# A change to a kernel

A Trainium2 kernel in raw Bass. Each change is traced through the code before it is run; then its result is given, and at the end why.

## The inputs

From the reference program:

~~~python
D_MODEL = 1024
BATCH = 1
SEQ = 1024
DEPTH = 1
RET_HEADS = 8
RET_QK = 64
RET_V = 64
RET_WIDTH = RET_HEADS * RET_V
DIFF_HEADS = 4
DIFF_QK = 64
DIFF_V = 2 * DIFF_QK
DIFF_WIDTH = DIFF_HEADS * DIFF_V
MIX_WIDTH = RET_WIDTH + DIFF_WIDTH
W_RQ = RET_HEADS * RET_QK
W_RK = RET_HEADS * RET_QK
W_RV = RET_WIDTH
W_RG = RET_WIDTH
W_DQ = DIFF_HEADS * 2 * DIFF_QK
W_DK = DIFF_HEADS * 2 * DIFF_QK
W_DV = DIFF_WIDTH
IN_WIDTH = W_RQ + W_RK + W_RV + W_RG + W_DQ + W_DK + W_DV
IN_SPLITS = (W_RQ, W_RQ + W_RK, W_RQ + W_RK + W_RV, W_RQ + W_RK + W_RV + W_RG,
             W_RQ + W_RK + W_RV + W_RG + W_DQ, W_RQ + W_RK + W_RV + W_RG + W_DQ + W_DK)
CHUNK = 128
Q_BLOCK = 128
ROPE_BASE = 10000.0
SUBLN_EPS = 1e-5
LN_EPS = 1e-5
N_EXPERTS = 16
N_GROUPS = 4
EXPERTS_PER_GROUP = N_EXPERTS // N_GROUPS
TOP_K = 2
D_EXPERT = 512
ALPHA = (2 * DEPTH) ** 0.25
BETA = (8 * DEPTH) ** -0.25
N_MOD = 6
kernel_name = 'hybrid_retention_diffattn_moe_deepnorm_adaln'
~~~

The reference program's inputs, by name, type and shape:

~~~text
x: float32 [1, 1024, 1024]
c: float32 [1, 1024]
w_ada: float32 [1, 1024, 6144]
b_ada: float32 [1, 6144]
w_in: float32 [1, 1024, 3584]
w_out: float32 [1, 1024, 1024]
lambda_q1: float32 [1, 64]
lambda_k1: float32 [1, 64]
lambda_q2: float32 [1, 64]
lambda_k2: float32 [1, 64]
diff_subln: float32 [1, 128]
ln_mix_g: float32 [1, 1024]
ln_mix_b: float32 [1, 1024]
ln_ffn_g: float32 [1, 1024]
ln_ffn_b: float32 [1, 1024]
router_w: float32 [1024, 16]
router_b: float32 [16]
w_gate: float32 [1, 16, 1024, 512]
w_up: float32 [1, 16, 1024, 512]
w_down: float32 [1, 16, 512, 1024]
~~~

## The kernel

This version passes the check below. Parts that the changes do not touch are left out, as marked.

~~~python
import math
from contextlib import ExitStack
import concourse.bass as bass
from concourse import mybir
P = 128
D = 1024
S = 1024
NT = S // P
KC = D // P
H = 512
RET_H, DH = 8, 64
PAIRS = RET_H // 2
DIFF_H = 4
# ... lines 14 to 24 left out
QUARTERS = 4
LAMBDA_INIT = 0.8 - 0.6 * math.exp(0.0)
CONST_PARTS = [("ident", P), ("causal", P), ("neg_mask", P), ("before", P), ("cos", NT * 32), ("sin", NT * 32),
               ("v_decay", RET_H), ("q_decay", RET_H), ("chunk_decay", PAIRS), ("lower", EPG * EPG), ("steps", NT - 1)]
CONST_AT = {}
_at = 0
for _n, _w in CONST_PARTS:
# ... lines 32 to 47 stand in the diff
    ALU, ACT, AX = mybir.AluOpType, mybir.ActivationFunctionType, mybir.AxisListType
    z_rows = nc.dram_tensor("z_rows", (S, D), f32)
    slot_ids = nc.dram_tensor("slot_ids", (IDX_TILES * P, 1), i32)
    x1_rows = nc.dram_tensor("x1_rows", (S, D), f32)
    y_rows = nc.dram_tensor("y_rows", (MAX_TILES * P, D), f32)
    w_ada_v = w_ada[0].rearrange("(p k) n -> p k n", k=KC)
# ... lines 54 to 57 left out
    with ExitStack() as ctx:
        def sb(name, shape, dt=f32):
            return ctx.enter_context(nc.sbuf_tensor(name, shape, dt))
        def sem(name):
            return ctx.enter_context(nc.semaphore(name))
        start_of = {}
        def region(name, shape):
# ... lines 65 to 71 stand in the diff
        M = region("region_m", [P, 8192])
# ... lines 73 to 78 stand in the diff
        down_w = [f32r_in(f"down_{n}", "region_a", at, 4096) for n, at in (("hi", 0), ("lo", 4096))]
        hg_parts = [f32r_in(f"hg_{n}", "region_c", at, D) for n, at in (("hi", 2048), ("lo", 3072))]
        heT_parts = [f32r_in(f"heT_{n}", "region_c", at, DE) for n, at in (("hi", 5120), ("lo", 5632))]
        raw = [ring[0][:].rearrange("p k n -> p (k n)"), V[:]]
# ... lines 83 to 88 stand in the diff
        small = sb("small", [P, 224])
        ts_i = sb("ts_i", [1, NE + 1], i32)
        def const(name):
            a, b = CONST_AT[name]
            return cst[:, a:b]
# ... lines 94 to 100 stand in the diff
        xn = B[:].rearrange("p (t d) -> p t d", t=NT)
        rqT = B[:, 0:4096].rearrange("p (c s) -> p c s", c=PAIRS)
# ... lines 103 to 115 stand in the diff
        he = C[:, 4608:5120]
        yb = C[:, 6144:7168]
        idx_all = C[:, 7168:7168 + IDX_TILES].bitcast(i32)
        idx_cur = C[:, 7232:7233].bitcast(i32)
        tok_i = C[:, 7240:7240 + NT].bitcast(i32)
        rt = C[:, 4736:7168]
# ... lines 122 to 137 stand in the diff
            return small[:, a:a + n]
        eps_c = cols(0, 1)
        cond = cols(1, KC)
        craw = cols(9, KC)
# ... lines 142 to 158 left out
        subg = sb("subg", [P, P])
        slot_i = sb("slot_i", [P, 2, NT], i32)
        id_at = sb("id_at", [P, 2, NT], i32)
        id_low = small[:, 190:190 + 2 * NT].bitcast(i32).rearrange("p (j t) -> p j t", j=2)
        psum = ctx.enter_context(nc.psum_tensor("psum", [P, 8, H], f32))
        def bank(i):
# ... lines 165 to 171 stand in the diff
        r_off = rt[:, 1792:1792 + (NT + 1) * NE]
# ... lines 173 to 179 stand in the diff
            sem("ada_summed"), sem("mod_done"), sem("mod_stored"), sem("var_ready"))
        std_ready, xn_ready, turned, hT_act = (
            sem("std_ready"), sem("xn_ready"), sem("turned"), sem("hT_act"))
        hT_dve, proj_done, rot_ready, rotT_done = (
            sem("hT_dve"), sem("proj_done"), sem("rot_ready"), sem("rotT_done"))
# ... lines 185 to 190 left out
        a_ready, aT_done, aT_stored, av_done = (
            sem("a_ready"), sem("aT_done"), sem("aT_stored"), sem("av_done"))
        ssq_ready, rms_std, ln_in, mix_ready = (
            sem("ssq_ready"), sem("rms_std"), sem("ln_in"), sem("mix_ready"))
        mixT_done, mixT_stored, o_done, o_free = (
            sem("mixT_done"), sem("mixT_stored"), sem("o_done"), sem("o_free"))
# ... lines 197 to 200 left out
        z_ready, zT_done, h2_act, h2_dve = (
            sem("z_ready"), sem("zT_done"), sem("h2_act"), sem("h2_dve"))
# ... lines 203 to 208 left out
        starts_ready, gathered, xgT_done, hg_stored = (
            sem("starts_ready"), sem("gathered"), sem("xgT_done"), sem("hg_stored"))
# ... lines 211 to 225 left out
        proj_free = [sem(f"proj_free{i}") for i in range(2)]
# ... lines 227 to 229 left out
        z_out = [sem(f"z_out{i}") for i in range(2)]
        raw_in = [[sem(f"raw_in{i}_{k}") for k in range(QUARTERS)] for i in range(2)]
# ... lines 232 to 238 left out
        block = ctx.enter_context(nc.Block())
        he_half = (slice(0, DE // 2), slice(DE // 2, DE))
        def quarter(k):
            return slice(k * 1024, (k + 1) * 1024)
# ... lines 243 to 249 left out
        def bc(ap, shape, at):
            for d in at:
# ... lines 252 to 254 left out
            if count > 0:
                engine.wait_ge(semaphore, count)
# ... lines 257 to 277 stand in the diff
                for k in range(QUARTERS):
                    if after:
                        sp.wait_ge(lo_ready, after(k))
                    dst = raw[parity][:, quarter(k)].rearrange("p (k n) -> p k n", k=chunks)
                    sp.dma_start(dst, src[:, k * chunks:(k + 1) * chunks]).then_inc(raw_in[parity][k], 16)
            sp.wait_ge(mod_done, len(ADA_ORDER))
            load_raw(0, 0, 0)
            sp.wait_ge(x1_out, 16 * NT)
            sp.wait_ge(x1_ready, NT)
            sp.wait_ge(o_done, NT)
            sp.wait_ge(logits_done, NT)
# ... lines 289 to 294 left out
            def store_y(g):
                sp.wait_ge(y_stored, g + 2)
                sp.dma_start(y_rows.ap()[bass.ds(g * P, P), :], yb).then_inc(y_out, 16)
            sp.wait_ge(starts_ready, 1)
            sp.sem_inc(y_out, 16)
            with sp.Fori(0, NE // 2) as i:
                for q in range(2):
# ... lines 302 to 305 left out
                    else:
                        with sp.If(i < NE // 2 - 1):
                            load_next(i, q)
                        with sp.If(i > NE // 2 - 2):
                            sp.wait_ge(y_done, first + 1)
                            sp.dma_start(x1_end, x1_rows.ap().rearrange("(t p) d -> p t d", p=P)).then_inc(x1_in, 16)
# ... lines 312 to 315 left out
            for t in range(NT):
                sp.wait_ge(biased, t + 1)
                sp.dma_start(out_v[:, t], fin[:, t % YBUF]).then_inc(out_done[t % YBUF], 16)
            for b in range(YBUF):
                sp.wait_ge(out_done[b], 16 * NT // YBUF)
        @block.gpsimd
        def _(pool):
            pool.dma_start(craw, c.rearrange("o (p k) -> (o p) k", k=KC)).then_inc(small_in, 16)
            pool.dma_start(cst[:], consts).then_inc(consts_in, 16)
            pool.dma_start(b12[:], b_ada[0].rearrange("(b n) -> b n", n=H)).then_inc(small_in, 16)
# ... lines 326 to 332 left out
            for g in range(NE, MAX_TILES):
                pool.dma_start(y_rows.ap()[g * P:(g + 1) * P, :], g2b[:]).then_inc(y_zeroed, 16)
# ... lines 335 to 342 stand in the diff
            for t in range(NT):
                pool.wait_ge(un_ready, t + 1)
# ... lines 345 to 364 left out
            def gather(g):
                pool.wait_ge(xgT_done, g + 1)
                pool.tensor_copy(idx_cur, idx_all[:, bass.ds(g, 1)]).then_inc(idx_ready, 1)
                pool.wait_ge(idx_ready, g + 1)
                pool.sem_inc(passed, 1)
                pool.indirect_dma_start(xg, None, z_rows.ap(),
                                        bass.IndirectOffsetOnAxis(ap=idx_cur, axis=0)).then_inc(gathered, 16)
                pool.wait_ge(gathered, g * 16 + 16)
            with pool.Fori(0, total + 1) as g:
                gather(g)
            pool.wait_ge(lo_ready, 3 * NE * QUARTERS)
            pool.dma_start(ln_g, ffn_g[0].partition_broadcast(P)).then_inc(ffn_in, 16)
            pool.dma_start(ln_b, ffn_b[0].partition_broadcast(P)).then_inc(ffn_in, 16)
            pool.wait_ge(y_out, total * 16 + 16)
            pool.sem_inc(passed, 1)
# ... lines 380 to 396 left out
        def _(act):
            for t in range(NT):
                act.dma_start(xn[:, t], x_v[:, t]).then_inc(x_in[t], 16)
            act.wait_ge(small_in, 144)
            nc.scalar.activation(cond, craw, ACT.Silu).then_inc(cond_ready, 1)
            act.wait_ge(lam_sums, 1)
            nc.scalar.activation(lam4[:, 2:4], lam4[:, 0:2], ACT.Exp).then_inc(lam_exp, 1)
            for t in range(NT):
# ... lines 405 to 407 left out
                act.wait_ge(xn_inv, t + 1)
# ... lines 409 to 422 stand in the diff
                                     ).then_inc(rotT_stored, 1)
# ... lines 424 to 436 stand in the diff
                    rows = slice(q * DH, (q + 1) * DH)
                    last = nc.scalar.activation(dqT[q][rows, j // 2, (j % 2) * H:(j % 2 + 1) * H], bank(g % 2)[rows, :],
                                                ACT.Copy, scale=DH ** -0.5)
                last.then_inc(proj_free[g % 2], 1)
            for j in range(NT):
                from_projection(6 * NT + j, dkT[:, j // 2, (j % 2) * H:(j % 2 + 1) * H])
# ... lines 443 to 450 left out
            def store_turned(i):
                act.wait_ge(aT_done, i + 1)
                if i >= 2:
                    act.wait_ge(av_done, i - 1)
# ... lines 455 to 464 left out
            def store_mixT(t):
                act.wait_ge(mixT_done, t + 1)
                if t >= 2:
                    act.wait_ge(o_done, t - 1)
                nc.scalar.activation(mixT[t % 2], bank2(0).rearrange("p (k n) -> p k n", k=KC), ACT.Copy
                                     ).then_inc(mixT_stored, 1)
# ... lines 471 to 476 stand in the diff
                    wait_nonzero(act, ovar, t)
                    act.dma_start(xr[:, (t + 1) % 2], x_v[:, t + 1]).then_inc(xr_in[(t + 1) % 2], 16)
# ... lines 479 to 483 left out
            def renormed(t):
# ... lines 485 to 488 left out
                if t >= 2:
                    act.wait_ge(z_out[b], 16 * (t // 2))
                    act.wait_ge(zT_done, t - 1)
# ... lines 492 to 494 left out
                nc.scalar.activation(x1[:, t], x1[:, t], ACT.Copy, scale=ALPHA).then_inc(x1_scaled, 1)
                act.dma_start(z_rows.ap()[t * P:(t + 1) * P, :], z[:, b]).then_inc(z_out[b], 16)
                act.wait_ge(x1_scaled, t + 1)
                act.dma_start(x1_rows.ap()[t * P:(t + 1) * P, :], x1[:, t]).then_inc(x1_out, 16)
            def modulated(t):
                act.wait_ge(zT_done, t + 1)
# ... lines 501 to 505 left out
            def split_hi(dst, parity, loaded, quarters=range(QUARTERS)):
                for k in quarters:
                    act.wait_ge(raw_in[parity][k], loaded)
                    nc.scalar.activation(dst[:, quarter(k)], raw[parity][:, quarter(k)], ACT.Copy).then_inc(hi_ready, 1)
# ... lines 510 to 523 left out
            def modulate_gathered(g):
# ... lines 525 to 530 left out
                nc.scalar.activation(hg_parts[0][:], hgf, ACT.Copy).then_inc(hg_hi_ready, 1)
            def expert_tile(g, first=None, i=None, q=None):
# ... lines 533 to 538 left out
                nc.scalar.activation(sg, bank(0), ACT.Silu).then_inc(silu_done, 1)
# ... lines 540 to 557 left out
                            split_next_gate()
# ... lines 559 to 564 stand in the diff
                for q in range(2):
# ... lines 566 to 571 left out
            def weigh(t):
                y1 = ygath[:, t % YBUF, 1]
                act.wait_ge(y_in[t % YBUF][1], 16 * (t // YBUF + 1))
                nc.scalar.activation(y1, y1, ACT.Copy, scale=gates[:, 1, t:t + 1]).then_inc(y1_scaled, 1)
# ... lines 576 to 588 left out
        def _(dve):
            steps = [0]
            def link(ins):
                steps[0] += 1
                ins.then_inc(dve_step, 1)
                dve.wait_ge(dve_step, steps[0])
            def mark(ins):
                steps[0] += 1
                ins.then_inc(dve_step, 1)
            def wait_marks():
                dve.wait_ge(dve_step, steps[0])
# ... lines 600 to 612 left out
            for i in range(2):
                link(nc.vector.tensor_tensor(lamv[:, 2 * i, :], lamv[:, 2 * i, :], lamv[:, 2 * i + 1, :], ALU.mult))
                ins = nc.vector.tensor_reduce(lam4[:, i:i + 1], lamv[:, 2 * i, :], AX.X, ALU.add)
                if i == 0:
                    mark(ins)
            ins.then_inc(lam_sums, 1)
            mark(nc.vector.tensor_scalar(subg[:], subg[:], 1.0 - LAMBDA_INIT, None, ALU.mult))
            dve.wait_ge(lam_exp, 1)
            link(nc.vector.tensor_tensor(nlam, lam4[:, 3:4], lam4[:, 2:3], ALU.subtract))
# ... lines 622 to 630 stand in the diff
                                                         in1=w[:, 0, :], op0=ALU.mult, op1=ALU.add)
                    if k < KC - 1:
                        link(ins)
                ins.then_inc(ada_summed, 1)
            def mod_store(b):
                dve.wait_ge(mod_done, ADA_ORDER.index(b) + 1)
                vec, half = b // 2, b % 2
                if vec in (2, 5):
                    dst = (g1b if vec == 2 else g2b[:, :])[:, half * H:(half + 1) * H]
                    nc.vector.tensor_copy(dst, mod_bank(b)).then_inc(mod_stored, 1)
                else:
                    at, one = {0: (0, 0.0), 1: (1, 1.0), 3: (2, 0.0), 4: (3, 1.0)}[vec]
                    nc.vector.tensor_scalar(modcol[:, at, half * 4:half * 4 + 4], mod_bank(b)[:, 0:4], one, None,
                                            ALU.add).then_inc(mod_stored, 1)
            for m in range(4):
# ... lines 646 to 649 left out
                for t in (2 * m, 2 * m + 1):
# ... lines 651 to 653 left out
                    invert(l_std[:, t % 2:t % 2 + 1], aggr[:, t % 2], l_rstd[:, t % 2:t % 2 + 1], l_nb[:, t % 2:t % 2 + 1],
# ... lines 655 to 670 stand in the diff
                tb = t2.rearrange("p (h a d) -> p h a d", h=RET_H, a=2)
# ... lines 672 to 674 left out
                mark(nc.vector.tensor_tensor(ta, v, bc(cos_t[:, t], [P, RET_H, 2, 32], (1, 1)), ALU.mult))
                mark(nc.vector.tensor_tensor(tb[:, :, 0], v[:, :, 1], sin_b, ALU.mult))
                nc.vector.tensor_tensor(tb[:, :, 1], v[:, :, 0], sin_b, ALU.mult).then_inc(proj_free[i % 2], 1)
                wait_marks()
                dve.wait_ge(proj_free[i % 2], i // 2 + 1)
                if 2 <= i < NT:
                    dve.wait_ge(rotT_done, i - 1)
# ... lines 682 to 700 stand in the diff
                dve.wait_ge(rs_done, n + 1)
                wait_nonzero(dve, ro_done, n)
                mark(nc.vector.tensor_tensor(pm[:, 0], bank(3).rearrange("p (c n) -> p c n", c=PAIRS),
# ... lines 704 to 711 stand in the diff
                xc = t2.rearrange("p (h d) -> p h d", h=RET_H)
                sq = qrot[:, 0].rearrange("p (h d) -> p h d", h=RET_H)
                wait_marks()
                for r in range(2):
                    ins = nc.vector.tensor_tensor(o[:, :, r], bank(5 + r)[:, 0:PAIRS * DH].rearrange("p (c d) -> p c d", c=PAIRS),
# ... lines 717 to 719 left out
                ins.then_inc(ro_free, 1)
# ... lines 721 to 733 left out
                link(nc.vector.tensor_tensor(xc, oh, bc(hsum, [P, RET_H, DH], (2,)), ALU.subtract))
                link(nc.vector.tensor_tensor(sq, xc, xc, ALU.mult))
                nc.vector.tensor_reduce(hvar, sq, AX.X, ALU.add).then_inc(rvar_ready, 1)
# ... lines 737 to 751 stand in the diff
                    nc.vector.tensor_reduce(negmax[:, i % 2, q:q + 1], bank2(2 * q)[:, 0:keys(i // DIFF_H)], AX.X, ALU.max,
                                            negate=True).then_inc(max_ready, 1)
            def combine(i):
                b, qb, h = i % 2, i // DIFF_H, i % DIFF_H
# ... lines 756 to 764 left out
            def heads_out(qb):
                dve.wait_ge(av_done, DIFF_H * (qb + 1))
                o = dif_out[:, qb].rearrange("p (h e) -> p h e", h=DIFF_H)
                nc.vector.tensor_tensor(o, bank(6).rearrange("p (h e) -> p h e", h=DIFF_H),
                                        bc(r1[:, qb % 2], [P, DIFF_H, P], (2,)), ALU.mult).then_inc(av_free, 1)
# ... lines 770 to 774 left out
            for i in range(NT * DIFF_H):
                if i % DIFF_H == 1 and i > 1:
                    heads_out(i // DIFF_H - 1)
                combine(i)
# ... lines 779 to 787 stand in the diff
            def mix(t):
                o = dif_out[:, t].rearrange("p (h e) -> p h e", h=DIFF_H)
                link(nc.vector.tensor_tensor(o, o, bc(ssq[:, t * DIFF_H:(t + 1) * DIFF_H], [P, DIFF_H, P], (2,)), ALU.mult))
                nc.vector.tensor_tensor(o, o, bc(subg[:], [P, DIFF_H, P], (1,)), ALU.mult).then_inc(mix_ready, 1)
            def mixed(t):
                b = t % 2
                dve.wait_ge(o_done, t + 1)
                nc.vector.tensor_tensor(u[:, b], bank2(2), g1b, ALU.mult).then_inc(o_free, 1)
# ... lines 796 to 808 left out
            def modulated(t):
                dve.wait_ge(zT_done, t + 1)
# ... lines 811 to 815 left out
            def split_lo(parts, parity, count):
                for k in range(QUARTERS) if callable(count) else [count]:
                    dve.wait_ge(hi_ready, count(k) if callable(count) else k + 1)
                    nc.vector.tensor_tensor(parts[1][:, quarter(k)], raw[parity][:, quarter(k)],
                                            parts[0][:, quarter(k)].bitcast(f32), ALU.subtract).then_inc(lo_ready, 1)
            mix(0)
            mix(1)
            for t in range(NT + 2):
# ... lines 824 to 830 left out
                    mixed(t)
# ... lines 832 to 839 stand in the diff
            nc.vector.tensor_tensor(te(r_exp), te(r_exp), bc(r_row, [P, NT, NE], (2,)), ALU.subtract).then_inc(lmax_ready, 1)
# ... lines 841 to 938 left out
            for buffer_free, halves in ((he_ready, 2), (heT_stored, 2), (y_stored, 1)):
                dve.sem_inc(buffer_free, halves)
# ... lines 941 to 974 left out
        def _(pe):
            mm, tr = nc.tensor.matmul, nc.tensor.transpose
            def modulation(b):
                m = ADA_ORDER.index(b)
                vec = b // 2
# ... lines 980 to 986 stand in the diff
                else:
                    for q in range(4):
                        mm(out_b[:, q:q + 1], w[:, 0, q * P:(q + 1) * P], ones[:, 0:1], start=True, stop=False)
                        last = mm(out_b[:, q:q + 1], b12[:, q * P:(q + 1) * P], ident[0:12, b:b + 1],
                                  start=False, stop=True)
                last.then_inc(mod_done, 1)
# ... lines 993 to 995 left out
            pe.wait_ge(cond_ready, 1)
# ... lines 997 to 1027 stand in the diff
                if i >= 2:
                    pe.wait_ge(rotT_stored, i - 1)
                src = qrot[:, i % 2] if i < NT else rk[:, i - NT]
# ... lines 1031 to 1049 stand in the diff
                wait_nonzero(pe, rp_ready, n)
                here = slice(n * P, (n + 1) * P)
                for p in range(PAIRS):
                    for r in range(2):
                        rows = slice(r * DH, (r + 1) * DH)
# ... lines 1055 to 1062 stand in the diff
                if n >= 1:
                    wait_nonzero(pe, state_ready, n)
                for p in range(PAIRS):
                    for r in range(2):
# ... lines 1067 to 1070 left out
                        if n > 0:
                            last = mm(o, rqT[rows, p, here], state[rows, p], start=False, stop=True)
                last.then_inc(ro_done, 1)
                if n < NT - 1:
                    for p in range(PAIRS):
# ... lines 1076 to 1091 stand in the diff
            def scores(i, q):
                qb, h = i // DIFF_H, i % DIFF_H
                wait_nonzero(pe, exp_done[q], i)
                for a in range(0, keys(qb), H):
                    n = min(H, keys(qb) - a)
# ... lines 1097 to 1108 left out
            def times_v(i):
# ... lines 1110 to 1116 left out
                last.then_inc(av_done, 1)
            for i in range(NT * DIFF_H + 2):
                if i >= 2:
                    turn_probs(i - 2)
                if i < NT * DIFF_H:
                    scores(i, 0)
                if i >= 2:
                    times_v(i - 2)
# ... lines 1125 to 1131 stand in the diff
                for k in range(KC):
                    src = ret_out if k < 4 else dif_out
# ... lines 1134 to 1147 stand in the diff
                pe.wait_ge(z_ready, t + 1)
                wait_nonzero(pe, h2_act, t)
                wait_nonzero(pe, h2_dve, t)
                for k in range(KC):
                    last = tr(bank(4 + k // 4)[:, (k % 4) * P:(k % 4 + 1) * P], z[:, t % 2, k * P:(k + 1) * P], ident)
                last.then_inc(zT_done, 1)
# ... lines 1154 to 1159 left out
            pe.wait_ge(exp_done[0], NT * DIFF_H)
            pe.wait_ge(exp_done[1], NT * DIFF_H)
            pe.wait_ge(mod_stored, len(ADA_ORDER))
# ... lines 1163 to 1176 left out
            mm(bank(1)[:, 0:NT * NE], ones[:], r_mask, start=True, stop=True).then_inc(count_done, 1)
# ... lines 1178 to 1181 left out
            def rows_times(out_bank, right, before_step):
                for k in range(KC):
                    before_step(k)
                    here, cols_k = slice(k * P, (k + 1) * P), slice(k * H, (k + 1) * H)
# ... lines 1186 to 1189 left out
            def expert_tile(g, q, first=None, i=None):
# ... lines 1191 to 1208 left out
                if first is not None:
                    pe.wait_ge(lo_ready, split_count(i, q, 2, QUARTERS))
# ... lines 1211 to 1227 left out
            for buffer_free in (xgT_done, up_done, y_done):
                pe.sem_inc(buffer_free, 1)
            pe.sem_inc(heT_done, 2)
# ... lines 1231 to 1280 left out
~~~

## The check

Each version is built for the chip and then run in the instruction-level simulator with its race detector on. The run must end, and the outputs must be finite and agree with the reference within bounds. A version can fail by a data race, a semaphore race, a deadlock, NaN or inf, wrong values, a read of memory that it has not written, or a refusal by the build. The simulator fills memory that was never written with NaN and refuses most reads of bytes that still belong to an earlier tile.

## Change 1, to the kernel above

~~~diff
--- before.py
+++ after.py
@@ -32,16 +32,18 @@
     CONST_AT[_n] = (_at, _at + _w)
     _at += _w
 CONST_W = _at
-RING = 3
 RQ, RK, RV, RG, DQ, DK, DV = range(7)
 BLOCKS = [("ada", 0), ("ada", 1), ("ada", 2), ("ada", 3), ("in", RQ), ("in", RK), ("ada", 6), ("in", RV), ("ada", 7),
-          ("in", RG), ("ada", 8), ("in", DV), ("ada", 9), ("in", DQ), ("ada", 4), ("in", DK), ("ada", 5), ("ada", 10),
-          ("ada", 11), ("out", 0), ("out", 1)]
+          ("in", RG), ("ada", 8), ("in", DV), ("ada", 9), ("in", DQ), ("ada", 10), ("in", DK), ("ada", 11), ("ada", 4),
+          ("ada", 5), ("out", 0), ("out", 1)]
+PLACES = 5
+PLACE = {("ada", 1): 1, ("ada", 2): 2, ("ada", 3): 3, ("in", RQ): 4, ("out", 0): 1, ("out", 1): 2}
 ADA_ORDER = [b for k, b in BLOCKS if k == "ada"]
 PROJ_ORDER = [b for k, b in BLOCKS if k == "in"]
-def slot_use(kind, b):
-    n = BLOCKS.index((kind, b))
-    return n % RING, n // RING + 1
+def place_use(kind, b):
+    place = PLACE.get((kind, b), 0)
+    before = BLOCKS[:BLOCKS.index((kind, b)) + 1]
+    return place, sum(PLACE.get(x, 0) == place for x in before)
 def build(nc, x, c, w_ada, b_ada, w_in, w_out, lq1, lk1, lq2, lk2, subln, mix_g, mix_b, ffn_g, ffn_b, router_w,
           router_b, w_gate, w_up, w_down, consts, token_ids, out):
     f32, f32r, i32 = mybir.dt.float32, mybir.dt.float32r, mybir.dt.int32
@@ -65,7 +67,7 @@
             t = sb(name, shape)
             start_of[name] = nc.sbuf_base - 4 * math.prod(shape[1:])
             return t
-        ring = [region(f"ring{i}", [P, KC, H]) for i in range(RING)]
+        ring = [region(f"ring{i}", [P, KC, H]) for i in range(3)]
         A = region("region_a", [P, 8192])
         B = region("region_b", [P, 8192])
         C = region("region_c", [P, 8192])
@@ -73,6 +75,9 @@
         V = region("region_v", [P, 4096])
         def f32r_in(name, where, at, n):
             return nc.alloc_sbuf_tensor_at(name, [P, n], f32r, offset=start_of[where] + 4 * at)
+        hT_hi = f32r_in("hT_hi", "region_a", 0, 8192)
+        hT_lo = [f32r_in("hT_lo0", "region_m", 0, 4096), f32r_in("hT_lo1", "region_v", 0, 4096)]
+        in_w = [f32r_in("in_hi", "ring1", 0, 4096), f32r_in("in_lo", "ring2", 0, 4096)]
         gate_w = [[f32r_in(f"gate{q}_{n}", w, at, 4096) for n, at in (("hi", a0), ("lo", a1))]
                   for q, (w, a0, a1) in enumerate((("region_b", 0, 4096), ("ring1", 0, 4096)))]
         up_w = [f32r_in(f"up_{n}", "region_m", at, 4096) for n, at in (("hi", 0), ("lo", 4096))]
@@ -83,6 +88,7 @@
         cst = sb("cst", [P, CONST_W])
         ones = sb("ones", [P, P])
         g2b = sb("g2b", [P, D])
+        rg_even = sb("rg_even", [P, H])
         b12 = sb("b12", [12, H])
         modcol = sb("modcol", [P, 4, KC])
         rw = sb("rw", [P, KC, NE])
@@ -94,7 +100,6 @@
         ident = const("ident")
         cos_t = const("cos").rearrange("p (t a) -> p t a", t=NT)
         sin_t = const("sin").rearrange("p (t a) -> p t a", t=NT)
-        hT = A[:].rearrange("p (k s) -> p k s", k=KC)
         probs = A[:, 0:4096].rearrange("p (b c n) -> p b c n", b=2, c=2)
         aT = A[:, 4096:6144].rearrange("p (b n) -> p b n", b=2)
         x1 = A[:].rearrange("p (t d) -> p t d", t=NT)
@@ -103,13 +108,16 @@
         rkT = B[:, 4096:8192].rearrange("p (c s) -> p c s", c=PAIRS)
         dkT = rkT
         rk = C[:, 0:4096].rearrange("p (t n) -> p t n", t=NT)
+        ret_out = rk
+        hTf = C[:, 0:2048].rearrange("p (b n) -> p b n", b=2)
         vs = C[:, 4096:8192].rearrange("p (t n) -> p t n", t=NT)
-        g1b = C[:, 0:1024]
-        dqT = [rqT, C[:, 1024:5120].rearrange("p (c s) -> p c s", c=DIFF_H)]
-        xr = C[:, 1024:3072].rearrange("p (b d) -> p b d", b=2)
-        u = C[:, 3072:5120].rearrange("p (b d) -> p b d", b=2)
-        z = C[:, 5120:7168].rearrange("p (b d) -> p b d", b=2)
-        mixT = [a.rearrange("p (k n) -> p k n", k=KC) for a in (C[:, 7168:8192], V[:, 3072:4096])]
+        dv = vs
+        g1b = A[:, 7168:8192]
+        xr = C[:, 4096:6144].rearrange("p (b d) -> p b d", b=2)
+        u = C[:, 6144:8192].rearrange("p (b d) -> p b d", b=2)
+        z = M[:, 4096:6144].rearrange("p (b d) -> p b d", b=2)
+        mixT = [a.rearrange("p (k n) -> p k n", k=KC) for a in (M[:, 6144:7168], V[:, 3072:4096])]
+        places = [r[:] for r in ring] + [C[:, at:at + 4096].rearrange("p (k n) -> p k n", k=KC) for at in (0, 4096)]
         xg = C[:, 0:1024]
         hgf = C[:, 1024:2048]
         sg = C[:, 4096:4608]
@@ -122,16 +130,16 @@
         x1_end = B[:].rearrange("p (t d) -> p t d", t=NT)
         ygath = M[:].rearrange("p (b j d) -> p b j d", b=YBUF, j=2)
         fin = A[:, 0:4096].rearrange("p (b d) -> p b d", b=YBUF)
-        ret_out = M[:, 0:4096].rearrange("p (t n) -> p t n", t=NT)
-        dif_out = M[:, 4096:8192].rearrange("p (t n) -> p t n", t=NT)
+        dif_out = M[:, 0:4096].rearrange("p (t n) -> p t n", t=NT)
+        dqT = [rqT, M[:, 4096:8192].rearrange("p (c s) -> p c s", c=DIFF_H)]
         t1 = M[:, 4096:4608]
         t2 = M[:, 4608:5120]
         qrot = M[:, 5120:6144].rearrange("p (b n) -> p b n", b=2)
+        rgs = [rg_even[:], qrot[:, 1]]
         pm = M[:, 6144:7168].rearrange("p (r c n) -> p r c n", r=2, c=PAIRS)
         state = M[:, 7168:7424].rearrange("p (c e) -> p c e", c=PAIRS)
         state_new = M[:, 7424:7680].rearrange("p (c e) -> p c e", c=PAIRS)
         lamv = M[:, 7680:7936].rearrange("p (v n) -> p v n", v=4)
-        dv = V[:].rearrange("p (t n) -> p t n", t=NT)
         ln_g, ln_b = V[:, 0:1024], V[:, 1024:2048]
         h2T = V[:, 2048:3072].rearrange("p (k n) -> p k n", k=KC)
         def cols(a, n):
@@ -165,7 +173,7 @@
             return psum[:, i, :]
         def bank2(i):
             return psum[:, i:i + 2, :].rearrange("p b n -> p (b n)")
-        sqt = C[:, 7168:7680]
+        sqt = V[:, 2048:2560]
         r_exp, r_prob = rt[:, 0:128], rt[:, 128:256]
         r_gt, r_eq = rt[:, 256:768], rt[:, 768:1280]
         r_rank, r_mask, r_tmp, r_tot = rt[:, 1280:1408], rt[:, 1408:1536], rt[:, 1536:1664], rt[:, 1664:1792]
@@ -173,7 +181,9 @@
         r_group, r_grank = rt[:, 1952:1984], rt[:, 1984:2016]
         r_row, r_lo, r_hi = rt[:, 2016:2024], rt[:, 2024:2032], rt[:, 2032:2040]
         r_tiles, r_start = rt[:, 2048:2064], rt[:, 2064:2081]
-        slot_loaded = [sem(f"slot_loaded{i}") for i in range(RING)]
+        place_loaded = [sem(f"place_loaded{i}") for i in range(PLACES)]
+        in_hi, in_lo, in_used = sem("in_hi"), sem("in_lo"), sem("in_used")
+        hT_hi_ready, hT_stored, ret_stored = sem("hT_hi_ready"), sem("hT_stored"), sem("ret_stored")
         consts_in, small_in, cond_ready, ones_ready = (
             sem("consts_in"), sem("small_in"), sem("cond_ready"), sem("ones_ready"))
         ada_summed, mod_done, mod_stored, var_ready = (
@@ -257,21 +267,25 @@
         def keys(qb):
             return (qb + 1) * P
         def mod_bank(b):
-            return bank(2 if b in (0, 1, 2, 3, 6, 7, 8, 9, 4) else 7)
-        def used_up(kind, b):
-            if kind == "ada":
-                return mod_done, ADA_ORDER.index(b) + 1
-            if kind == "in":
-                return proj_done, NT * (PROJ_ORDER.index(b) + 1)
-            return o_done, NT
+            return bank(7 if b in (4, 5) else 2)
+        def place_free(kind, b):
+            if kind == "out":
+                return proj_done, NT * len(PROJ_ORDER)
+            before = [x for x in BLOCKS[:BLOCKS.index((kind, b))] if PLACE.get(x, 0) == PLACE.get((kind, b), 0)]
+            if not before:
+                return None
+            k0, b0 = before[-1]
+            if k0 == "ada":
+                return mod_done, ADA_ORDER.index(b0) + 1
+            return in_lo, QUARTERS * (PROJ_ORDER.index(b0) + 1)
         @block.sync
         def _(sp):
-            for n, (kind, b) in enumerate(BLOCKS):
-                s, _ = slot_use(kind, b)
-                if n >= RING:
-                    sp.wait_ge(*used_up(*BLOCKS[n - RING]))
+            for kind, b in BLOCKS:
+                place, _ = place_use(kind, b)
+                if place_free(kind, b):
+                    sp.wait_ge(*place_free(kind, b))
                 src = {"ada": w_ada_v, "in": w_in_v, "out": w_out_v}[kind][:, :, b * H:(b + 1) * H]
-                sp.dma_start(ring[s][:], src).then_inc(slot_loaded[s], 16)
+                sp.dma_start(places[place], src).then_inc(place_loaded[place], 16)
             def load_raw(e, j, parity, after=None):
                 src = (w_gate, w_up, w_down)[j][0][bass.ds(e, 1)].rearrange("o (k p) n -> p (o k) n", p=P)
                 chunks = (FK if j == 2 else KC) // QUARTERS
@@ -335,8 +349,9 @@
             pool.wait_ge(rs_done, NT)
             pool.wait_ge(ro_done, NT)
             pool.memset(dqT[0][DH:P], 0.0).then_inc(dq_zeroed, 1)
+            pool.wait_ge(ret_stored, NT)
             pool.memset(dqT[1][0:DH], 0.0).then_inc(dq_zeroed, 1)
-            pool.wait_ge(av_done, NT * DIFF_H)
+            pool.wait_ge(proj_done, NT * len(PROJ_ORDER))
             pool.dma_start(ln_g, mix_g[0].partition_broadcast(P)).then_inc(ln_in, 16)
             pool.dma_start(ln_b, mix_b[0].partition_broadcast(P)).then_inc(ln_in, 16)
             pool.wait_ge(ln_in, 32)
@@ -409,14 +424,40 @@
                 nc.scalar.activation(xn[:, t], xn[:, t], ACT.Identity, scale=l_rstd[:, b:b + 1], bias=l_nb[:, b:b + 1]
                                      ).then_inc(xn_ready, 1)
             act.wait_ge(mod_stored, 4)
-            for t in range(NT):
+            def split_in(b):
+                n = PROJ_ORDER.index(b)
+                place, uses = place_use("in", b)
+                src = places[place].rearrange("p k n -> p (k n)")
+                act.wait_ge(place_loaded[place], 16 * uses)
+                for k in range(QUARTERS):
+                    if n >= 1 and k < QUARTERS - 1:
+                        act.wait_ge(in_used, (QUARTERS - 1) * (n - 1) + k + 1)
+                    elif n >= 1:
+                        act.wait_ge(proj_done, NT * n)
+                    nc.scalar.activation(in_w[0][:, quarter(k)], src[:, quarter(k)], ACT.Copy).then_inc(in_hi, 1)
+            def store_hT(t):
                 act.wait_ge(turned, 2 * t + 1)
+                if t >= 2:
+                    act.wait_ge(hT_stored, t - 1)
                 for k in range(4):
-                    last = nc.scalar.activation(hT[:, k, t * P:(t + 1) * P], bank((2 * t) % 4)[:, k * P:(k + 1) * P],
+                    last = nc.scalar.activation(hTf[:, t % 2, k * P:(k + 1) * P], bank((5, 7)[t % 2])[:, k * P:(k + 1) * P],
                                                 ACT.Identity, scale=modcol[:, 1, k:k + 1], bias=modcol[:, 0, k:k + 1])
                 last.then_inc(hT_act, 1)
+                act.wait_ge(hT_act, t + 1)
+                act.wait_ge(hT_dve, t + 1)
+                nc.scalar.activation(hT_hi[:].rearrange("p (k s) -> p k s", k=KC)[:, :, t * P:(t + 1) * P],
+                                     hTf[:, t % 2].rearrange("p (k n) -> p k n", k=KC), ACT.Copy).then_inc(hT_hi_ready, 1)
+            store_hT(0)
+            store_hT(1)
+            split_in(RQ)
             for i in range(2 * NT):
                 t = i % NT
+                if i + 2 < NT:
+                    store_hT(i + 2)
+                if i == NT - 2:
+                    split_in(RK)
+                if i == 2 * NT - 2:
+                    split_in(RV)
                 act.wait_ge(rotT_done, i + 1)
                 nc.scalar.activation((rqT, rkT)[i // NT][:, :, t * P:(t + 1) * P],
                                      bank(3 + i % 2).rearrange("p (c n) -> p c n", c=PAIRS), ACT.Copy
@@ -424,13 +465,23 @@
             def from_projection(g, dst, func=ACT.Copy, scale=1.0):
                 act.wait_ge(proj_done, g + 1)
                 nc.scalar.activation(dst, bank(g % 2), func, scale=scale).then_inc(proj_free[g % 2], 1)
-            for t in range(NT):
-                from_projection(3 * NT + t, ret_out[:, t], ACT.Silu)
+            split_in(RG)
             for n in range(NT):
-                from_projection(4 * NT + n, dv[:, n])
+                if n == NT - 1:
+                    split_in(DV)
+                if n >= 2:
+                    act.wait_ge(ret_stored, n - 1)
+                from_projection(3 * NT + n, rgs[n % 2], ACT.Silu)
                 act.wait_ge(rvar_ready, n + 1)
                 nc.scalar.activation(hstd, hvar, ACT.Sqrt, bias=eps_c, scale=1.0 / DH).then_inc(rstd_ready, 1)
+            for t in range(NT):
+                if t == NT - 1:
+                    split_in(DQ)
+                from_projection(4 * NT + t, dv[:, t])
+            act.wait_ge(ret_stored, NT)
             for j in range(NT):
+                if j == NT - 1:
+                    split_in(DK)
                 g = 5 * NT + j
                 act.wait_ge(proj_done, g + 1)
                 for q in range(2):
@@ -471,6 +522,7 @@
             def mixed(t):
                 b = t % 2
                 if t == 0:
+                    act.wait_ge(av_done, NT * DIFF_H)
                     for n in range(2):
                         act.dma_start(xr[:, n], x_v[:, n]).then_inc(xr_in[n], 16)
                 elif t + 1 < NT:
@@ -559,6 +611,9 @@
             act.wait_ge(starts_ready, 1)
             act.sem_inc(silu_done, 1)
             act.wait_ge(x1_out, 16 * NT)
+            act.wait_ge(z_out[0], 16 * NT // 2)
+            act.wait_ge(z_out[1], 16 * NT // 2)
+            act.wait_ge(zT_done, NT)
             act.wait_ge(xgT_done, 2)
             modulate_gathered(0)
             with act.Fori(0, NE // 2) as i:
@@ -622,9 +677,9 @@
             mark(nc.vector.tensor_scalar(nlam, nlam, -LAMBDA_INIT, None, ALU.add))
             dve.wait_ge(cond_ready, 1)
             def ada_sum(b):
-                s, uses = slot_use("ada", b)
-                w = ring[s]
-                dve.wait_ge(slot_loaded[s], 16 * uses)
+                place, uses = place_use("ada", b)
+                w = places[place]
+                dve.wait_ge(place_loaded[place], 16 * uses)
                 link(nc.vector.tensor_scalar(w[:, 0, :], w[:, 0, :], cond[:, 0:1], None, ALU.mult))
                 for k in range(1, KC):
                     ins = nc.vector.scalar_tensor_tensor(out=w[:, 0, :], in0=w[:, k, :], scalar=cond[:, k:k + 1],
@@ -655,16 +710,49 @@
                            xn_inv)
                 mod_store(m)
             dve.wait_ge(mod_stored, 4)
-            for t in range(NT):
+            def split_in(b):
+                n = PROJ_ORDER.index(b)
+                src = places[place_use("in", b)[0]].rearrange("p k n -> p (k n)")
+                for k in range(QUARTERS):
+                    dve.wait_ge(in_hi, QUARTERS * n + k + 1)
+                    nc.vector.tensor_tensor(in_w[1][:, quarter(k)], src[:, quarter(k)], in_w[0][:, quarter(k)].bitcast(f32),
+                                            ALU.subtract).then_inc(in_lo, 1)
+            def store_hT(t):
                 dve.wait_ge(turned, 2 * t + 2)
+                if t >= 2:
+                    dve.wait_ge(hT_stored, t - 1)
                 for k in range(4, KC):
-                    last = nc.vector.tensor_scalar(hT[:, k, t * P:(t + 1) * P],
-                                                   bank((2 * t + 1) % 4)[:, (k - 4) * P:(k - 3) * P],
+                    last = nc.vector.tensor_scalar(hTf[:, t % 2, k * P:(k + 1) * P],
+                                                   bank((6, 2)[t % 2])[:, (k - 4) * P:(k - 3) * P],
                                                    modcol[:, 1, k:k + 1], modcol[:, 0, k:k + 1], ALU.mult, ALU.add)
                 last.then_inc(hT_dve, 1)
+                dve.wait_ge(hT_hi_ready, t + 1)
+                hi = hT_hi[:].rearrange("p (k s) -> p k s", k=KC)
+                full = hTf[:, t % 2].rearrange("p (k n) -> p k n", k=KC)
+                here = slice(t * P, (t + 1) * P)
+                for r in range(2):
+                    ks = slice(4 * r, 4 * r + 4)
+                    ins = nc.vector.tensor_tensor(hT_lo[r][:].rearrange("p (k s) -> p k s", k=4)[:, :, here], full[:, ks],
+                                                  hi[:, ks, here].bitcast(f32), ALU.subtract)
+                    if r == 0:
+                        mark(ins)
+                ins.then_inc(hT_stored, 1)
+            store_hT(0)
+            store_hT(1)
+            split_in(RQ)
             dve.wait_ge(consts_in, 16)
             for i in range(2 * NT):
                 t = i % NT
+                if i + 2 < NT:
+                    store_hT(i + 2)
+                if i == NT - 1:
+                    split_in(RK)
+                if i == NT + 3:
+                    ada_sum(6)
+                if i == NT + 6:
+                    mod_store(6)
+                if i == 2 * NT - 1:
+                    split_in(RV)
                 dve.wait_ge(proj_done, i + 1)
                 v = bank(i % 2).rearrange("p (h a d) -> p h a d", h=RET_H, a=2)
                 ta = t1.rearrange("p (h a d) -> p h a d", h=RET_H, a=2)
@@ -682,19 +770,19 @@
                 dst = (qrot[:, t % 2] if i < NT else rk[:, t]).rearrange("p (h a d) -> p h a d", h=RET_H, a=2)
                 mark(nc.vector.tensor_tensor(dst[:, :, 0], ta[:, :, 0], tb[:, :, 0], ALU.subtract))
                 nc.vector.tensor_tensor(dst[:, :, 1], ta[:, :, 1], tb[:, :, 1], ALU.add).then_inc(rot_ready, 1)
-            ada_sum(6)
             for t in range(NT):
+                if t == 3:
+                    ada_sum(7)
+                if t == 6:
+                    mod_store(7)
+                if t == NT - 1:
+                    split_in(RG)
                 g = 2 * NT + t
                 dve.wait_ge(proj_done, g + 1)
                 nc.vector.tensor_tensor(vs[:, t].rearrange("p (h d) -> p h d", h=RET_H),
                                         bank(g % 2).rearrange("p (h d) -> p h d", h=RET_H),
                                         bc(const("v_decay"), [P, RET_H, DH], (2,)), ALU.mult
                                         ).then_inc(proj_free[g % 2], 1)
-                if t == 4:
-                    mod_store(6)
-            ada_sum(7)
-            mod_store(7)
-            ada_sum(8)
             q_dec = const("q_decay").rearrange("p (c r) -> p c r", r=2)
             dve.wait_ge(rot_ready, 2 * NT)
             for n in range(NT):
@@ -704,8 +792,12 @@
                                              bc(const("causal"), [P, PAIRS, P], (1,)), ALU.mult))
                 nc.vector.tensor_tensor(pm[:, 1], bank(4).rearrange("p (c n) -> p c n", c=PAIRS),
                                         bc(const("causal"), [P, PAIRS, P], (1,)), ALU.mult).then_inc(rp_ready, 1)
-                if n == 4:
+                if n == 3:
+                    ada_sum(8)
+                if n == 5:
                     mod_store(8)
+                if n == NT - 1:
+                    split_in(DV)
                 dve.wait_ge(ro_done, n + 1)
                 o = t1.rearrange("p (c r d) -> p c r d", c=PAIRS, r=2)
                 oh = t1.rearrange("p (h d) -> p h d", h=RET_H)
@@ -737,15 +829,17 @@
                 dve.wait_ge(rstd_ready, n + 1)
                 link(nc.vector.reciprocal(hstd, hstd))
                 link(nc.vector.tensor_tensor(xc, xc, bc(hstd, [P, RET_H, DH], (2,)), ALU.mult))
-                if n == 0:
-                    dve.wait_ge(proj_free[0], 4 * NT // 2)
-                    dve.wait_ge(proj_free[1], 4 * NT // 2)
-                mark(nc.vector.tensor_tensor(ret_out[:, n], t2, ret_out[:, n], ALU.mult))
-            for b in (9, 4, 5, 10):
+                dve.wait_ge(proj_free[n % 2], (3 * NT + n) // 2 + 1)
+                mark(nc.vector.tensor_tensor(ret_out[:, n], t2, rgs[n % 2], ALU.mult))
+                wait_marks()
+                dve.sem_inc(ret_stored, 1)
+            for b, block in ((9, DQ), (10, DK), (11, None), (4, None)):
                 ada_sum(b)
                 if b == 10:
                     dve.wait_ge(y_zeroed, 16 * (MAX_TILES - NE))
                 mod_store(b)
+                if block is not None:
+                    split_in(block)
             def maxima(i):
                 for q in range(2):
                     dve.wait_ge(s_done[q], i + 1)
@@ -779,9 +873,9 @@
                 if i + 1 < NT * DIFF_H:
                     maxima(i + 1)
                 if i == 5:
-                    ada_sum(11)
+                    ada_sum(5)
                 if i == 7:
-                    mod_store(11)
+                    mod_store(5)
             heads_out(NT - 1)
             dve.wait_ge(rms_std, 1)
             link(nc.vector.reciprocal(ssq, ssq))
@@ -832,8 +926,6 @@
                 if 1 <= t <= NT:
                     renormed(t - 1)
             dve.wait_ge(logits_done, NT)
-            dve.wait_ge(z_out[0], 16 * NT // 2)
-            dve.wait_ge(z_out[1], 16 * NT // 2)
             te = lambda a: a.rearrange("p (t e) -> p t e", e=NE)
             link(nc.vector.tensor_tensor(te(r_exp), te(bank(7)[:, 0:NT * NE]), bc(router_bc[:], [P, NT, NE], (1,)), ALU.add))
             link(nc.vector.tensor_reduce(r_row, te(r_exp), AX.X, ALU.max))
@@ -980,7 +1072,7 @@
                 pe.wait_ge(ada_summed, m + 1)
                 if m >= 1:
                     pe.wait_ge(mod_stored, m)
-                w, out_b = ring[slot_use("ada", b)[0]], mod_bank(b)
+                w, out_b = places[place_use("ada", b)[0]], mod_bank(b)
                 if vec in (2, 5):
                     mm(out_b, ones[:], w[:, 0, :], start=True, stop=False)
                     last = mm(out_b, ident[0:12, b:b + 1].broadcast_to([12, P]), b12[:, :], start=False, stop=True)
@@ -997,31 +1089,38 @@
             for b in range(4):
                 modulation(b)
             pe.wait_ge(mod_stored, 4)
-            for t in range(NT):
+            def turn_x(t):
                 pe.wait_ge(xn_ready, t + 1)
                 if t >= 2:
-                    pe.wait_ge(hT_act, t - 1)
-                    pe.wait_ge(hT_dve, t - 1)
+                    pe.wait_ge(hT_stored, t - 1)
                 for k in range(KC):
-                    last = tr(bank((2 * t + k // 4) % 4)[:, (k % 4) * P:(k % 4 + 1) * P], xn[:, t, k * P:(k + 1) * P], ident)
+                    last = tr(bank(((5, 6), (7, 2))[t % 2][k // 4])[:, (k % 4) * P:(k % 4 + 1) * P],
+                              xn[:, t, k * P:(k + 1) * P], ident)
                     if k % 4 == 3:
                         last.then_inc(turned, 1)
-            pe.wait_ge(hT_act, NT)
-            pe.wait_ge(hT_dve, NT)
+            def hT_part(part, k, a, b):
+                if part == 0:
+                    return hT_hi[:, k * S + a:k * S + b]
+                return hT_lo[k // 4][:, (k % 4) * S + a:(k % 4) * S + b]
             def project(b, j):
-                g = NT * PROJ_ORDER.index(b) + j
-                s, uses = slot_use("in", b)
-                if j == 0:
-                    pe.wait_ge(slot_loaded[s], 16 * uses)
+                n = PROJ_ORDER.index(b)
+                g = NT * n + j
                 if g >= 2:
                     pe.wait_ge(proj_free[g % 2], g // 2)
+                if n == 0:
+                    pe.wait_ge(hT_stored, j + 1)
                 for k in range(KC):
-                    if b in (DQ, DK):
-                        last = mm(bank(g % 2), ring[s][:, k, (j // 2) * P:(j // 2 + 1) * P],
-                                  hT[:, k, (j % 2) * H:(j % 2 + 1) * H], start=(k == 0), stop=(k == KC - 1))
-                    else:
-                        last = mm(bank(g % 2), hT[:, k, j * P:(j + 1) * P], ring[s][:, k, :],
-                                  start=(k == 0), stop=(k == KC - 1))
+                    if j == 0 and k % 2 == 0:
+                        pe.wait_ge(in_lo, QUARTERS * n + k // 2 + 1)
+                    for left, right in ((0, 0), (0, 1), (1, 0)):
+                        if b in (DQ, DK):
+                            at = k * H + (j // 2) * P
+                            pair = in_w[left][:, at:at + P], hT_part(right, k, (j % 2) * H, (j % 2 + 1) * H)
+                        else:
+                            pair = hT_part(left, k, j * P, (j + 1) * P), in_w[right][:, k * H:(k + 1) * H]
+                        last = mm(bank(g % 2), *pair, start=(k == left == right == 0), stop=(k == KC - 1 and left == 1))
+                    if j == NT - 1 and k % 2 == 1 and k < KC - 1:
+                        last.then_inc(in_used, 1)
                 last.then_inc(proj_done, 1)
             def turn_rotated(i):
                 pe.wait_ge(rot_ready, i + 1)
@@ -1031,19 +1130,21 @@
                 for p in range(PAIRS):
                     last = tr(bank(3 + i % 2)[:, p * P:(p + 1) * P], src[:, p * P:(p + 1) * P], ident)
                 last.then_inc(rotT_done, 1)
+            turn_x(0)
+            turn_x(1)
             for i in range(2 * NT):
                 project((RQ, RK)[i // NT], i % NT)
+                if i + 2 < NT:
+                    turn_x(i + 2)
                 if i >= 1:
                     turn_rotated(i - 1)
+                if i == NT + 4:
+                    modulation(6)
             for t in range(NT):
                 project(RV, t)
                 if t == 0:
                     turn_rotated(2 * NT - 1)
-                if t == 3:
-                    modulation(6)
-            for t in range(NT):
-                project(RG, t)
-                if t == 3:
+                if t == 4:
                     modulation(7)
             pe.wait_ge(rotT_stored, 2 * NT)
             for n in range(NT):
@@ -1055,8 +1156,8 @@
                         last = mm(bank(3 + r)[:, p * P:(p + 1) * P], rkT[rows, p, here], rqT[rows, p, here],
                                   start=True, stop=True)
                 last.then_inc(rs_done, 1)
-                project(DV, n)
-                if n == 3:
+                project(RG, n)
+                if n == 4:
                     modulation(8)
                 pe.wait_ge(rp_ready, n + 1)
                 wait_nonzero(pe, ro_free, n)
@@ -1076,16 +1177,12 @@
                         last = mm(bank(7)[:, p * P:(p + 1) * P], rk[:, n, p * P:(p + 1) * P], vs[:, n, p * P:(p + 1) * P],
                                   start=True, stop=True)
                     last.then_inc(kv_done, 1)
-            for j in range(NT):
-                project(DQ, j)
-                if j == 3:
-                    modulation(9)
-            for j in range(NT):
-                project(DK, j)
-                if j == 3:
-                    modulation(4)
-            modulation(5)
-            modulation(10)
+            for b, ada in ((DV, 9), (DQ, 10), (DK, 11)):
+                for j in range(NT):
+                    project(b, j)
+                    if j == 4:
+                        modulation(ada)
+            modulation(4)
             pe.wait_ge(proj_free[0], 7 * NT // 2)
             pe.wait_ge(proj_free[1], 7 * NT // 2)
             pe.wait_ge(dq_zeroed, 2)
@@ -1125,7 +1222,7 @@
                 if i < NT * DIFF_H:
                     scores(i, 1)
                 if i == 7:
-                    modulation(11)
+                    modulation(5)
             def turn_mixed(t):
                 pe.wait_ge(mix_ready, t + 1)
                 wait_nonzero(pe, mixT_stored, t)
@@ -1134,14 +1231,14 @@
                     last = tr(bank(k // 4)[:, (k % 4) * P:(k % 4 + 1) * P], src[:, t, (k % 4) * P:(k % 4 + 1) * P], ident)
                 last.then_inc(mixT_done, 1)
             def project_out(t, half):
-                s, uses = slot_use("out", half)
+                place, uses = place_use("out", half)
                 if t == 0:
-                    pe.wait_ge(slot_loaded[s], 16 * uses)
+                    pe.wait_ge(place_loaded[place], 16 * uses)
                 if half == 0:
                     pe.wait_ge(mixT_stored, t + 1)
                     wait_nonzero(pe, o_free, t)
                 for k in range(KC):
-                    last = mm(bank(2 + half), mixT[t % 2][:, k], ring[s][:, k, :], start=(k == 0), stop=(k == KC - 1))
+                    last = mm(bank(2 + half), mixT[t % 2][:, k], places[place][:, k, :], start=(k == 0), stop=(k == KC - 1))
                 if half == 1:
                     last.then_inc(o_done, 1)
             def turn_z(t):
~~~

### Trace

1. The diff, hunk by hunk.
 - BLOCKS reordered; `RING` becomes five places; `PLACE` sends ada 1/2/3 to 1/2/3, RQ to 4, out 0/1 to 1/2, the rest to 0.
 - New f32r views: `hT_hi` over region_a, `hT_lo` over M[0:4096] and V, `in_w` over ring1 and ring2. New `rg_even`, 2 KiB.
 - Moves: `ret_out` on C[0:4096], `hTf` on C[0:2048], `dv` on C[4096:8192], `g1b` on A[7168:8192], `xr`, `u` in C, `z` and `mixT[0]` in M, `dif_out` on M[0:4096], `dqT[1]` on M[4096:8192], `sqt` on V[2048:2560].
 - Semaphores: `place_loaded`, `in_hi`, `in_lo`, `in_used`, `hT_hi_ready`, `hT_stored`, `ret_stored`.
 - `mod_bank`: bank 7 for 4 and 5, else bank 2. SP waits use `place_free`.
 - Pool: waits on `ret_stored` and `proj_done`. ACT: splits, `store_hT`, gating, late z waits.
 - DVE: splits, ada sums moved, `ret_stored` increments. PE: three-product projections, modulations moved.

2. Loads. Place 0 carries ada0, RK, ada6, RV, ada7, RG, ada8, DV, ada9, DQ, ada10, DK, ada11, ada4, ada5. RK waits mod_done 1. ada6 waits in_lo 8, meaning RQ and RK are split. RV waits mod_done 5 (ada6 has index 4). ada7 waits in_lo 12; DQ waits mod_done 8; ada4 waits mod_done 10 and ada5 waits 11. `out` waits proj_done 56. SP issues ada5 before out, so out loads wait for modulation(4). place_use counts: out0 is use 2 of place 1, so the wait is 32. Place 4 covers C[4096:8192], which only `vs` writes later. The counts agree.

3. Could a split overwrite ring1 before ada1 is finished? ACT's split_in(RQ) follows `mod_stored >= 4`, which follows modulations 0 to 3. `in_w[1]` on ring2 is written after hi. Place 3 is C[0:4096], under `hTf`; store_hT(0) also follows `mod_stored >= 4` on ACT and on DVE. Closed.

4. hT_lo1 is on V and hT_lo0 on M[0:4096]; hT_hi covers A. Lambda vectors `lamv` are at M[7680:7936], outside. The LN statistics read B through xn, and rqT is also on B[0:4096]. Is xn still being read when rqT is stored? ACT stores rqT at trip i after rotT_done i+1. Columns t*128 of each of four pairs land at B[p*1024 + t*128], so trip 0 touches xn[0], xn[1], xn[2] and xn[3]. PE turns x two tiles ahead: turn_x(0), turn_x(1), then in trip 0 project(0) and turn_x(2), in trip 1 project(1), turn_x(3), then turn_rotated(0). rotT_done 1 therefore comes after turn_x(3) in PE order, and matmuls complete in program order. rqT trip 0 touches xn[0..3] only: closed. Trip 1 stores after turn_rotated(1), issued after turn_x(4); same four tiles. rkT starts at trip 8, when all turns are finished. Closed by PE's order.

5. The first trips as a cycle check. PE: turn_x(0), turn_x(1), project(0) waits hT_stored 1 and in_lo 1. ACT: store_hT(0) waits turned 1, writes hTf, waits hT_dve 1, writes hi. DVE: store_hT(0) waits turned 2, writes, waits hT_hi_ready 1, writes lo. Then tile 1, then split RQ: ACT in_hi 1 to 4, DVE in_lo 1 to 4. PE projects 0. turn_x(2) waits hT_stored 1. ACT trip 0: store_hT(2) waits turned 5 and hT_stored 1, then waits rotT_done 1. DVE trip 0: store_hT(2) before proj_done 1; this needs PE turn_x(2), which follows project(0), which needs no DVE work beyond the split. project(1) waits only hT_stored 2. project(2) waits proj_free[0] >= 1, from DVE trip 0. Progress.
 DVE trip 1: store_hT(3) needs hT_hi_ready 4, from ACT trip 1, which follows ACT trip 0's rotT_done 1. turn_rotated(0) follows turn_x(3) on PE and waits rot_ready 1 from DVE trip 0. No cycle.
 Trip 5: store_hT(7) uses turn_x(7) in PE trip 5. ACT reaches it after rotT_done 5, which is turn_rotated(4) in PE trip 5. Closed.

6. Splits of RK: ACT at i=6 waits in_used 1, 2, 3 and proj_done 8. in_used comes from j=7 at k=1, 3, 5, which are quarters 0 to 2; k=7 gives proj_done. ACT at i=6 has passed rotT_done 6. PE project(7) waits proj_free[1] >= 3, from DVE trip 5. DVE trip 6 needs proj_done 7, then trip 7 runs split_in(RK), waiting in_hi 5. DVE's trip-6 rotation waits rotT_done 5, and PE gives that in trip 5. ACT's split finishes after project(7), before its rotT_done 7. PE in trip 7 runs project(7), turn_rotated(6), with rotT wait 5: stored by ACT trip 4. Progress. Does DVE lo writing race a PE read? lo quarter k is written after in_hi, itself after in_used. Closed.
 At RV (i=14): proj_done 16 and place_loaded[0]; RV's load needs modulation(6). DVE ada_sum(6) is at i=11 and PE modulation(6) at i=12. PE reaches trip 12 needing proj_free from trip 10. ada6 load waits in_lo 8, reached at DVE trip 7. mod_store(6) is at DVE i=14, after PE's trip 12; modulation(6) precedes project(13). Fine.
 place_loaded for ada6 is use 3, for RV use 4: order ada0, RK, ada6, RV. Agrees.

7. RV: ada_sum(7) at DVE t=3 needs in_lo 12, from split RV on DVE at i=15. PE modulation(7) at t=4; DVE mod_store(7) at t=6. PE project(RV,5) follows modulation(7), fine. ACT split_in(RG) waits in_used and proj_done 24; DVE split(RG) at t=7 precedes its wait for proj_done 24, yet PE project(RV,7) needs proj_free[1] from t=5 only. RG's load needs mod_done 6. Closed.

8. Retention. rgs[1] is qrot[:,1], and `sq` is qrot[:,0], distinct. rgs[n%2] is rewritten by ACT after ret_stored n-1. PE n: scores in banks 3/4, project(RG,n) waits proj_free. Trip 7: ACT split_in(DV) precedes consuming RG 7 and waits proj_done 32, which needs project(RG,7), which needs proj_free[1] for g=31, >= 15 from g=29, ACT n=5. DV load needs modulation(8) at PE n=4; ada_sum(8) at DVE n=3 needs ada8's load after in_lo 16. mod_store(8) at n=5. PE n=4: modulation(8) waits ada_summed and mod_stored 6. All progress. DVE at n=7 splits DV before ro_done 8; needs in_hi from ACT n=7, which has rvar_ready 7 and rstd 7 done. Closed.
 ret_out[:, n] overlaps rk[:, n]. PE reads rk[:, n] in the kv matmul for n < 7. Does DVE's mark into ret_out[:, n] follow it? kv_done is waited in the state update, in left-out or unchanged DVE lines 721 to 733, which stand before the head normalisation in the trip; state_ready must depend on kv_done. That update precedes the ret_out write on DVE in program order. For n=7 no kv read exists. The printed lines show no contrary order.

9. `dve.sem_inc(ret_stored, 1)` comes after `wait_marks()`, which waits dve_step for completed instructions, so the sequencer increment is safe.

10. dv on C[4096:8192] overlaps vs. ACT stores dv[:,0] after proj_done 33; project(DV,0) follows all kv and o matmuls on PE. Closed by PE completion order. For dqT[1] on M[4096:8192], covering t1, t2, qrot, pm, state: ACT waits ret_stored 8; pool's memset too. rotT reads of qrot are long over; state's PE reads precede ro_done 8. dqT[0] shares rqT, whose last reads precede ro_done 8; pool waits this.
 DQ splits: ACT at t=7 of DV splits DQ, waiting proj_done 40; DVE loop b=9: ada_sum(9), mod_store(9), split DQ. ada9 loads after in_lo 20, PE modulation(9) after DV j=4. DQ load follows mod_done 8. ACT's in_hi precedes DV 7's consumption. DK likewise: ada10 index 8, mod_done 9 frees place 0.
 mod_store(10) and mod_store(11) write g2b. Pool's y zeroing reads g2b; b=10 waits y_zeroed. mod_bank 2 for both halves is serialized by mod_stored.

11. g1b is written by mod_store(4) and mod_store(5) at A[7168:8192], under hT_hi. PE's modulation(4) follows all projections, so A is free. probs A[0:4096], aT to 6144: disjoint. But x1 is A whole, x1[:,7] = A[7168:8192], which is g1b. mixed(t) reads g1b at each t; x1[:,7] is first written by Pool, after its wait for `un_ready` 8, which ACT raises only after `orstd` 8, from DVE's mixed(7). So g1b is dead when x1[:,7] is first written. Whether the ada5 bank, 7, collides with attention: modulation(5) after trip 7; previously bank 7 served 4, 5, 10 and 11 there. mod_bank(4) in bank 7 follows kv reads. Closed.

12. Order of modulation(5): ada_sum(5) at DVE i=5, load after mod_done 11 (modulation 4). ADA indices: 4 is 10, 5 is 11. PE's mod 4 waits ada_summed 11, DVE order 9, 10, 11, 4. Matches.

13. V: mix LN loads by pool wait proj_done 56, when hT_lo1 is dead. sqt V[2048:2560] belongs to attention, beginning after projections; mixT[1] V[3072:4096] and h2T V[2048:3072] come later. `dif_out` M[0:4096] is first written after av_done. z at M[4096:6144] and mixT[0] at M[6144:7168] overlie dqT[1]; ACT's mixT store waits mixT_done, after all scores. For xr at C[4096:6144], over dv, ACT waits av_done 32. u over dv is written by DVE after o_done. z is later.
 z then lies under `up_w` (M). ACT gained waits on z_out and zT_done before expert splitting. Are there earlier M writes? Load targets raw are ring0 and V; V's mix LN is guarded by SP's x1_ready. up_w hi is ACT's; the ACT waits stand after starts_ready. Router `rt` C[4736:7168] formerly overlaid z and now overlays xr and u; u reads are finished on DVE by x1_ready, and xr DMAs consumed. The dropped DVE z_out waits are thus not needed there. ygath on M is late.
 Gate 0 hi/lo on B and gate 1 on ring1/ring2: ring1 and ring2 hold out weights, free at o_done 8, waited by SP before every raw load but the first, `load_raw(0, 0, 0)`.

14. Precision pieces: start flag `k == left == right == 0` is true only for k=0, (0,0); stop at k=7, left 1. The lo tensors are f32r written by VectorE; operands both f32r. `hT_lo0` layout is four k of 1024, matching the index. src full width k*H matches flattening. Left out is the SBUF total: growth is 2 KiB for rg_even plus nothing else; no total can be formed.

15. PSUM banks of turn_x: 5, 6, 7, 2. modulation(6) uses bank 2 in trip 12, after DVE's tile-7 read. Projections use 0/1, rotations 3/4. turn_x(1) in bank 2 follows mod_stored 4. Closed.

16. No printed line yields a failure. The riskiest new access is the in-place reuse of ring1/ring2 by the next split, closed by `in_used` and `act.wait_ge(proj_done, NT * n)`; next is ret_out over rk, whose deciding wait is partly unseen. A pass is forecast, with residual risk in a race among overlaid regions.

Verdict before the run: it passes the check (chance of passing: 70 in 100).

### Result

The version failed with a data race.

~~~text
RaceCondition: Single-core race (core 0)
READ(z_rows) without proper synchronization with prior op WRITE(z_rows) that updates z_out0 to 64, but this READ only waited on z_out0 >= 48. Both are SDMA packets (numbered per (queue, engine) ring, over the whole run, in the order their producers registered them): prior is packets on HWDGE queue of Activation (qActDynamicHW) engines 0,1,2,3,4,5,6,7,8,9,10,11,12,13,14,15 (#28 on engine 0); current is packet #46 on SWDGE queue 0 (qPoolDynamic) engine 5: different DMA queues, and nothing but a waited semaphore orders packets across queues. Remedy: wait the earlier DMA's semaphore before issuing [cut]
Prior Instruction I-1457 : ACT DMACopy out=[dt.float32@z_rows_set+786432:[[1024, 128], [1, 1024]]] in=[dt.float32@region_m_set+4096:[[8192, 128], [1, 1024]]] queue=qActDynamicHW mode=Copy oob_is_err=True cce_op=AluOpType.bypass single_packet=False ant_dge_precooked=True  update:S[z_out0]+=16
Current Instruction I-600 :  PL DMACopy out=[dt.float32@region_c_set:[[8192, 128], [1, 1024]]] in=[dt.float32@z_rows_set:[[1024, 1024], [1, 1024]], dt.int32@region_c_set+7232:[[8192, 128], [1, 1]], R[Pool_last_index_598]] queue=qPoolDynamic mode=Copy oob_is_err=True cce_op=AluOpType.bypass single_packet=False ant_dge_precooked=False  update:S[gathered]+=16
~~~

## Trying a fix

The prior write is ACT's store from `z[:, 0]`: offset 786432 is 6 * 128 * 1024, so tile 6, whose completion lifts `z_out0` to 64. The current read is Pool's gather into `xg`, ordered only behind 48. That is `renormed(6)`'s own `16 * (t // 2)` wait, which covers tiles 0, 2 and 4. The change dropped both DVE `z_out` waits after `logits_done`. They freed the old `z` bytes, but also ordered every `z_rows` store before routing and so, through `starts_ready` and the indices, likely before the gather. Step 13 judged only the first use. ACT's new waits do not hold Pool. Tile 7 on `z_out[1]` has the same gap. Restoring both DVE waits orders all routing consumers, as in the passing version. The message's remedy is cut.

~~~diff
--- before.py
+++ after.py
@@ -927,4 +927,6 @@
                     renormed(t - 1)
             dve.wait_ge(logits_done, NT)
+            dve.wait_ge(z_out[0], 16 * NT // 2)
+            dve.wait_ge(z_out[1], 16 * NT // 2)
             te = lambda a: a.rearrange("p (t e) -> p t e", e=NE)
             link(nc.vector.tensor_tensor(te(r_exp), te(bank(7)[:, 0:NT * NE]), bc(router_bc[:], [P, NT, NE], (1,)), ALU.add))
~~~

Each `z_out` semaphore receives four stores of 16, so both waits for 64 are reachable, and ACT issues those stores without needing routing results. The gather follows DVE's routing, so both last stores come before it. No space or count changes, and ACT's waits still guard `z` under `up_w`. What remains is a second race hidden in the later expert phase, where regions C and M are reused; the printed orders there look closed. Chance of passing: 85 in 100.

The patched version passed the check.

The pass confirms that restoring the two DVE waits cures the race (the patched version was not run on a chip). They add more order than needed: all routing arithmetic again waits for the last stores, although in the printed lines only the gather reads `z_rows`. The try guessed at the left-out routing lines. "ACT's new waits do not hold Pool" is printed only for the `xgT_done` wait of the first `gather`, whose count PE primes; for the reported gather the message shows it, with 48 as the highest count waited.

## Why change 1 failed

The rule, in the Trainium skill's DMA page as in the message, is that only a waited completion semaphore orders transfers on different queues. Before the change, DVE's waits for the full count did this. The path from them to Pool lies in left-out lines, but the patched run shows that their order reaches the gather. A chip could gather stale rows (not run).

The trace in hindsight. Step 13 went wrong: "The dropped DVE z_out waits are thus not needed there." It tested them only against SBUF overlays, `rt` over `xr` and `u`. Neither the DRAM tensor nor Pool was followed. Step 16's "No printed line yields a failure" falls with it: the dropped waits are printed, and the store and the gather with them.

The printed `gather` waits on `xgT_done`, `idx_ready` and `gathered`, none of them raised by the store. PE's priming of `xgT_done` shows that this wait of the first gather needs nothing from ACT's new waits; some of Pool's lines before the loop are left out. The fault could thus be suspected from the printed lines, and the patched version's pass bears it out.

Step 11 also misstates the old banks. The old `mod_bank` put block 4 in bank 2, so bank 7 served 5, 10 and 11. Step 2's claim that only `vs` writes C[4096:8192] later is false too: `dv`, `xr` and `u` do.

To carry over. When a completion wait is dropped or moves to another engine, list every later writer of that DMA's source bytes and every later reader or writer of its destination, in DRAM too. Check that each one is still ordered after a count that covers the transfer, including the first trip of a loop whose semaphore is primed.
